# A change to a kernel

A Trainium2 kernel in raw Bass. Each change is traced through the code before it is run; then its result is given, and at the end why.

## The inputs

From the reference program:

~~~python
D_MODEL = 1024
BATCH = 1
SEQ = 256
DEPTH = 2
N_MIXERS = 4
PLE_DIM = 256
ALPHA = (2 * DEPTH) ** 0.25
BETA_INIT = (8 * DEPTH) ** -0.25
LN_EPS = 1e-5
GM_CHUNK = 128
GM_WIDTH = 2 * D_MODEL
GM_GROUPS = 8
FOX_HEADS = 16
FOX_HEAD_DIM = D_MODEL // FOX_HEADS
FOX_BLOCK = 128
GDN_HEADS = 8
GDN_DK = 128
GDN_DV = 128
GDN_CONV = 4
GDN_CHUNK = 64
SSD_INNER = 2 * D_MODEL
SSD_HEAD_DIM = 64
SSD_HEADS = SSD_INNER // SSD_HEAD_DIM
SSD_GROUPS = 4
SSD_STATE = 128
SSD_CONV = 4
SSD_CHUNK = 64
D_FF = 3584
N_EXPERTS = 8
TOP_K = 2
N_LAYERS_PER_MIXER = tuple((DEPTH - m + N_MIXERS - 1) // N_MIXERS for m in range(N_MIXERS))
N_DENSE = (DEPTH + 1) // 2
N_MOE = DEPTH // 2
kernel_name = "hybrid_interleaved_gmlp_fox_gdn_ssd_moe"
~~~

The reference program's inputs, by name, type and shape:

~~~text
x: float32 [1, 256, 1024]
p: float32 [2, 1, 256, 256]
ln_g: float32 [2, 2, 1024]
ln_b: float32 [2, 2, 1024]
gm_w_in: float32 [1, 1024, 4096]
gm_b_in: float32 [1, 4096]
gm_ln_g: float32 [1, 2048]
gm_ln_b: float32 [1, 2048]
gm_w_s: float32 [1, 8, 128, 128]
gm_b_s: float32 [1, 8, 128]
gm_w_out: float32 [1, 2048, 1024]
fox_w_in: float32 [1, 1024, 3088]
fox_b_f: float32 [1, 16]
fox_w_out: float32 [1, 1024, 1024]
gdn_w_in: float32 [0, 1024, 4112]
gdn_conv_w: float32 [0, 4, 3072]
gdn_a_log: float32 [0, 8]
gdn_dt_bias: float32 [0, 8]
gdn_norm_g: float32 [0, 128]
gdn_w_out: float32 [0, 1024, 1024]
ssd_w_in: float32 [0, 1024, 5152]
ssd_conv_w: float32 [0, 4, 3072]
ssd_conv_b: float32 [0, 3072]
ssd_dt_bias: float32 [0, 32]
ssd_a_log: float32 [0, 32]
ssd_d: float32 [0, 32]
ssd_norm_g: float32 [0, 2048]
ssd_w_out: float32 [0, 2048, 1024]
ffn_w_gate: float32 [1, 1024, 3584]
ffn_w_up: float32 [1, 1024, 3584]
ffn_w_down: float32 [1, 3584, 1024]
moe_w_router: float32 [1, 1024, 8]
moe_w_gate: float32 [1, 8, 1024, 3584]
moe_w_up: float32 [1, 8, 1024, 3584]
moe_w_down: float32 [1, 8, 3584, 1024]
ple_w_gate: float32 [2, 1024, 1024]
ple_b_gate: float32 [2, 1024]
ple_w_proj: float32 [2, 256, 1024]
~~~

## The kernel

This version passes the check below. Parts that the changes do not touch are left out, as marked.

~~~python
from contextlib import ExitStack
import concourse.bass as bass
from concourse import mybir
F32 = mybir.dt.float32
F32R = mybir.dt.float32r
BF16 = mybir.dt.bfloat16
I32 = mybir.dt.int32
ALU = mybir.AluOpType
ACT = mybir.ActivationFunctionType
AX = mybir.AxisListType.X
P = 128
# ... lines 12 to 18 stand in the diff
CUT = 64
LN_EPS = 1e-5
def build_trunk(nc, x, p, ln_g, ln_b, gm_w_in, gm_b_in, gm_ln_g, gm_ln_b, gm_w_s, gm_b_s, gm_w_out,
                fox_w_in, fox_b_f, fox_w_out, ffn_w_gate, ffn_w_up, ffn_w_down,
                moe_w_router, moe_w_gate, moe_w_up, moe_w_down, ple_w_gate, ple_b_gate, ple_w_proj, out):
    _, S, D = x.shape
    DEPTH = p.shape[0]
    PD = p.shape[3]
    T = S // P
    KD = D // P
    GW = gm_w_out.shape[1]
    GG = gm_w_s.shape[1]
    GC = GW // GG
    H = fox_b_f.shape[1]
    DH = D // H
    FA = DH + 2
    F = ffn_w_down.shape[1]
    NE = moe_w_router.shape[2]
    NJ = F // W
# ... lines 38 to 40 left out
    G_GIN = 0
    N_GIN = 2 * GW // W
# ... lines 43 to 59 stand in the diff
        return CUT if e >= BIG else CAP
# ... lines 61 to 70 stand in the diff
                if (k + 1) * len(wide) // (between + 1) == i + 1:
# ... lines 72 to 90 stand in the diff
                  (5, 0): 7, (5, 1): 8, (5, 2): 9, (5, 3): 10}
    ROWS = BIG * CAP + FEW * CUT
    TABLE = ROUNDS * ROWS
    PIECES = ((0, 0, 2), (1, 0, 2), (2, 0, 2), (3, 0, 1), (3, 1, 1), (0, 2, 1), (1, 2, 1), (2, 2, 1), (3, 2, 1))
# ... lines 95 to 97 left out
    cursor = [base]
    def at(name, shape, dt, offset=None):
        size = 4
        for n in shape[1:]:
            size *= n
        if offset is None:
            offset = cursor[0]
            cursor[0] += (size + 31) // 32 * 32
        return nc.alloc_sbuf_tensor_at(name, shape, dt, offset=offset), offset + (size + 31) // 32 * 32
# ... lines 107 to 113 stand in the diff
    hth = keep("hth", [P, KD, S], F32R)
    htl = keep("htl", [P, KD, S], F32R)
    xh, nxt = at("xh", [P, T, D], F32R, hth_at)
    xl, _ = at("xl", [P, T, D], F32R, nxt)
# ... lines 118 to 121 left out
    ln0, _ = at("ln0", [P, 4, D], F32, par_a)
    oth, nxt = at("oth", [P, KD // 2, S], F32R, par_a)
    otl, nxt = at("otl", [P, KD // 2, S], F32R, nxt)
    pn1, nxt = at("pn1", [P, T, PD], F32, nxt)
    pth1, nxt = at("pth1", [P, PD // P, S], F32R, nxt)
    assert nxt <= end_a
    pp1, nxt = at("pp1", [P, T, D], F32, par_a)
# ... lines 129 to 134 stand in the diff
    table = nc.dram_tensor("expert_rows", (TABLE + 1, D), F32)
    ple_b = keep("ple_b", [P, DEPTH, D])
# ... lines 137 to 145 left out
    upper_b, nxt = at("upper_b", [P, P], BF16, mask_at)
    ones_b, _ = at("ones_b", [P, P], BF16, mask_at + 2 * P)
# ... lines 148 to 210 left out
    u, nxt = at("u", [P, T, GW], F32, ph)
    v, nxt = at("v", [P, T, GW], F32, nxt)
    ws_raw, _ = at("ws_raw", [P, GG, P], F32, ph)
    ws_t, end = at("ws_t", [P, GG, P], F32, nxt)
    acc, nxt = at("acc", [P, T, D], F32, ph)
    bth, nxt = at("bth", [P, 4, S], F32R, nxt)
    btl, nxt = at("btl", [P, 4, S], F32R, nxt)
    ptl1, _ = at("ptl1", [P, PD // P, S], F32R, nxt + 4 * W)
    sg, nxt = at("sg", [P, T, W], F32, nxt)
    hb, nxt = at("hb", [P, T, W], F32, nxt)
    per_layer = nxt
    spare, _ = at("spare", [P, 2, 4, W], F32R, ph + 4 * T * D)
    assert ph + 4 * T * D + 4 * 8 * W == per_layer
# ... lines 224 to 232 stand in the diff
    pth, nxt = at("pth", [P, PD // P, S], F32R, nxt)
    ptl, nxt = at("ptl", [P, PD // P, S], F32R, nxt)
    turned_hb, _ = at("turned_hb", [P, 4, S], F32, nxt)
    bth2, half_pp = at("bth2", [P, 4, S], F32R, nxt)
    btl2, _ = at("btl2", [P, 4, S], F32R, half_pp)
    pp0, nxt = at("pp0", [P, T, D], F32, nxt)
    end = max(end, nxt)
    sig = acc
    q_nat, nxt = at("q_nat", [P, T, H, FA], F32, ph)
    k_nat, nxt = at("k_nat", [P, T, H, FA], F32, nxt)
    v_nat, nxt = at("v_nat", [P, T, D], F32, nxt)
    qk_t, nxt = at("qk_t", [P, 2, 2 * S], F32, nxt)
    prob, nxt = at("prob", [P, 3, 3 * P], F32, nxt)
    prob_t, nxt = at("prob_t", [P, 2, 3 * P], F32, nxt)
# ... lines 247 to 249 left out
    end = max(end, nxt + 96)
    assert end <= nc.sbuf_usable_end, (end, nc.sbuf_usable_end)
    ps = [nc.alloc_psum_tensor(f"ps{i}", [P, W], F32) for i in range(8)]
    def sem(name):
        return nc.alloc_semaphore(name)
    raw_landed = [sem(f"raw_landed{i}") for i in range(RAW)]
    raw_landed2 = [sem(f"raw_landed2_{i}") for i in range(4)]
    streams = [dict(hi=sem(f"hi_split{i}"), lo=sem(f"lo_split{i}"), used=sem(f"used{i}"),
                    tp=sem(f"tp_filled{i}"), tp_hi=sem(f"tp_hi{i}"), tp_lo=sem(f"tp_lo{i}"),
                    var=sem(f"ln_var{i}"), std=sem(f"ln_std{i}"), h=sem(f"h_ready{i}"),
                    gb=sem(f"gate_biased{i}"), gs=sem(f"gate_sigmoid{i}"))
               for i in range(2)]
# ... lines 262 to 295 left out
    down_hi = sem("down_hi")
# ... lines 297 to 333 left out
    st_copied = sem("st_copied")
    every_ready = sem("every_ready")
    gx_full = sem("gx_full")
    gx_act = sem("gx_act")
    gx_dve = sem("gx_dve")
    ring_landed = [sem(f"ring_landed{i}") for i in range(RING)]
    bt_ready = sem("bt_ready")
# ... lines 341 to 349 left out
    e_silu = sem("e_silu")
    e_hid = sem("e_hid")
# ... lines 352 to 356 left out
    def cols(w, n0, half):
        return w[half * 4 * P:(half + 1) * 4 * P, bass.ds(n0, W)].rearrange("(c p) n -> p c n", p=P)
    def rows(w, k0):
        return w[bass.ds(k0, 2 * P), :].rearrange("(c p) n -> p c n", p=P)
    def flat(t):
        return t.rearrange("p (c t) n -> p c (t n)", c=2)
    def o_chunk(p, which):
        if p < KD // 2:
            return (oth, otl)[which][:, p, :]
# ... lines 366 to 379 stand in the diff
    def _(sp):
        g = [0]
        def load(src, by_rows=False):
            n = g[0]
            g[0] += 1
            slot = n % RAW
# ... lines 386 to 406 left out
        def block_loads(first, g0, gate, up, j, skip=0):
            for n in range(skip, 4):
                wait_load(g0 + n, first + n, cols((gate, up)[n // 2], j * W, n % 2))
        def wait_load(gv, gs, src, by_rows=False):
            slot = gs % RAW
            sp.wait_ge(streams[0]["lo"], gv - RAW + 1)
            dst = flat(raw[:, slot]) if by_rows else raw[:, slot]
            sp.dma_start(dst, src).then_inc(raw_landed[slot], 16)
        def swiglu_loads(first, g0, gate, up, down, headed=False):
            block_loads(first, g0, gate, up, 0, 2 if headed else 0)
            with sp.Fori(1, NJ) as j:
                gj = sp.snap(g0 + 4 + (j - 1) * G_BLK)
                block_loads(first + 4, gj, gate, up, j)
# ... lines 420 to 426 stand in the diff
        for nb in range(2):
            for half in range(2):
# ... lines 429 to 434 left out
        load(rows(ple_w_proj[1], 0), True)
        expert_of = {}
# ... lines 437 to 471 stand in the diff
            if n == RING - 1:
                sp.wait_ge(placed, 1)
                find_experts()
        sp.wait_ge(route_ready, 1)
        with sp.If(sp.value_load(cnt_i[0:1, 0:1], min_val=0, max_val=S + CAP - CUT) > CAP):
# ... lines 477 to 489 stand in the diff
            for m in range(T):
                pieces = 2 if nb == 1 and m == T - 1 else 1
                for i in range(pieces):
                    sp.wait_ge(streams[1]["h"], 2 * T + 1 + nb * T + m + i)
                    part = slice(nb * W + i * (W // pieces), nb * W + (i + 1) * (W // pieces))
                    sp.dma_start(out[0, m * P:(m + 1) * P, part], h[:, m, part]).then_inc(out_landed, 16)
        sp.wait_ge(out_landed, 16 * (2 * T + 1))
    @block.gpsimd
    def _(pool):
# ... lines 499 to 555 left out
        def rest_lo(g, which=0):
            slot, ss = place(g, which)
            st = streams[which]
            if g:
                pool.wait_ge(st["lo"], g)
            pool.wait_ge(st["hi"], g + 1)
            pool.tensor_tensor(split[:, ss, 1], raw[:, slot], split[:, ss, 0].bitcast(F32), ALU.subtract).then_inc(st["lo"], 1)
# ... lines 563 to 589 left out
    def _(act):
        s0 = streams[0]
        def round_hi(g, which=0, times=1):
            slot, ss = place(g, which)
            st = streams[which]
            if which == 0:
                act.wait_ge(raw_landed[slot], 16 * (g // RAW + 1))
# ... lines 597 to 603 stand in the diff
        def round_at(gv, gs, rv):
            act.wait_ge(raw_landed[gs % RAW], rv * 16)
            act.wait_ge(s0["used"], gv - SPL + 1)
            nc.scalar.copy(split[:, gs % SPL, 0], raw[:, gs % RAW]).then_inc(s0["hi"], 1)
        nt = [0, 0]
        def tp_hi(dst, n=W, which=0):
            st = streams[which]
            act.wait_ge(st["tp"], nt[which] + 1)
            bank = ps[6 + nt[which] % 2]
# ... lines 613 to 616 left out
        def ln_sqrt(k, which=0, m=slice(None)):
            act.wait_ge(streams[which]["var"], k)
            nc.scalar.activation(std[:, m], var[:, m], ACT.Sqrt).then_inc(streams[which]["std"], 1)
        def stream_hi(which=0):
# ... lines 621 to 623 left out
        def norm_sqrt(k, m, which=0):
            ln_sqrt((0 if which else 1 + (k - 1) * T) + m + 1, which, slice(m, m + 1))
        def tile_hi(m, which=0):
# ... lines 627 to 694 left out
        with act.Fori(1, NJ - 1) as j:
# ... lines 696 to 698 left out
            round_at(gj + 6, g + 10, rj + ((g + 10) // RAW - (g + 4) // RAW))
# ... lines 700 to 714 stand in the diff
                nc.scalar.copy(pp[:, i // 2, i % 2 * W:(i % 2 + 1) * W], ps[banks[i]][:, :])\
# ... lines 716 to 741 left out
        def small_out(times, bank, n, tok=slice(0, S)):
# ... lines 743 to 819 left out
        for m in range(T):
            nc.scalar.copy(xh[:, m, :], h[:, m, :]).then_inc(xh_ready, 1)
        projected(G_PROJ, pp1, (4, 5, 0, 1), range(T, 2 * T))
        def gathered(done):
            for half in range(2):
                for k in range(0, KD, 2):
                    n = half * KD + k
# ... lines 827 to 833 stand in the diff
            act.wait_ge(s0["used"], ready)
            if reuse is not None:
                act.wait_ge(y_stored[b], reuse)
            if e >= BIG:
                nc.scalar.copy(y_out[:, b, 0:W], ps[5][:, :]).then_inc(y_copied, 2)
                act.wait_ge(y_copied, copied)
                for half in range(2):
                    act.dma_start(table[bass.ds(row, CUT), half * W:(half + 1) * W],
                                  y_out[half * CUT:(half + 1) * CUT, b, 0:W]).then_inc(y_stored[b], 16)
                return
            nc.scalar.copy(y_out[:, b, 0:W], ps[2][:, :]).then_inc(y_copied, 1)
            nc.scalar.copy(y_out[:, b, W:W + 2 * P], ps[3][:, 0:2 * P]).then_inc(y_copied, 1)
            act.wait_ge(y_copied, copied)
            act.dma_start(table[bass.ds(row, CAP), 0:3 * 2 * P], y_out[0:CAP, b, :]).then_inc(y_stored[b], 16)
            act.dma_start(table[bass.ds(row, CAP), 3 * 2 * P:D].rearrange("(g p) n -> p g n", g=3),
                          y_out[CAP:P, b, :].rearrange("p (g n) -> p g n", g=3)).then_inc(y_stored[b], 16)
        def experts(r, blocks=range(NB)):
            used0, full0, store0, copy0, row0, hid0 = [0 if r is None else act.snap(r * n)
# ... lines 852 to 873 stand in the diff
                    act.wait_ge(st_full, full0 + 1)
                    nc.scalar.copy(sel_t[0:CUT, :], ps[6][0:CUT, 0:S]).then_inc(st_copied, 1)
# ... lines 876 to 883 left out
        with act.If(most > CAP):
# ... lines 885 to 896 left out
            for b in range(2):
                act.wait_ge(y_stored[b], 32 * (4 * ROUNDS - b))
        with act.If(most <= CAP):
# ... lines 900 to 908 stand in the diff
        tile_hi(1, 1)
        ple(1, 0, 3, 4)
    @block.vector
    def _(dve):
        s0 = streams[0]
        step = [0, 0]
        def seq(ins, which=0):
# ... lines 916 to 919 left out
        def rest_lo(g, which=0, times=1):
            slot, ss = place(g, which)
            st = streams[which]
            dve.wait_ge(st["hi"], g + 1)
            nc.vector.tensor_tensor(split[:, ss, 1], raw[:, slot], split[:, ss, 0].bitcast(F32), ALU.subtract)\
                .then_inc(st["lo"], times)
# ... lines 926 to 930 left out
        def tp_lo(dst, hi, n=W, which=0):
# ... lines 932 to 939 left out
        def stream_lo(q, m, which=0):
            tp_lo(stream_t(htl, q, m), stream_t(hth, q, m), W, which)
        def ln_var(n_stats, which=0):
# ... lines 943 to 946 left out
        def ln_rstd(k, which=0, m=slice(None)):
# ... lines 948 to 953 left out
        def centre(t, m, part, gain, which=0):
# ... lines 955 to 959 left out
        def acc_stats(m, half, which=0):
            seq(nc.vector.bn_stats(stats[:, m, half, :], acc[:, m, half * W:(half + 1) * W]), which)
        def norm(k, total, par, n, which=0, meanwhile=None):
            for m in range(T):
                if m > 0 and which == 1:
                    stream_lo(0, m - 1, which)
                total(m, 0)
                if m > 0 and which == 0:
                    stream_lo(0, m - 1, which)
                if m > 0 and which == 1:
                    stream_lo(1, m - 1, which)
                acc_stats(m, 0, which)
                if m > 0 and which == 0:
                    stream_lo(1, m - 1, which)
                total(m, 1)
# ... lines 975 to 982 left out
                for half in range(2):
                    part = slice(half * W, (half + 1) * W)
# ... lines 985 to 1083 left out
        rest_lo(G_FFN, times=2)
# ... lines 1085 to 1149 left out
        for i in range(2 * T):
            part_in(i, (NJ - 2) * (2 * T - 1), g_last + 4, 4 + i % 2)
# ... lines 1152 to 1162 stand in the diff
        def ple(which, g0, pp, last):
            st = streams[which]
            if which == 1:
                dve.wait_ge(st["lo"], 2)
            for nb in range(2):
# ... lines 1168 to 1171 left out
                def bias(m, i=0, pieces=1):
                    n = W // pieces
                    part = slice(nb * W + i * n, nb * W + (i + 1) * n)
# ... lines 1175 to 1385 left out
        def add_weighted(m, half, bank):
            part = acc[:, m, half * W:(half + 1) * W]
            return nc.vector.scalar_tensor_tensor(out=part, in0=ps[bank][:, :], scalar=wcur[:, m:m + 1], in1=part,
                                                  op0=ALU.mult, op1=ALU.add)
        def add_rows(i, again):
# ... lines 1391 to 1394 left out
            nc.vector.scalar_tensor_tensor(out=acc[:, m, :], in0=rows_in[:, i % 3, :], scalar=w_top[:, k, m:m + 1],
                                           in1=acc[:, m, :], op0=ALU.mult, op1=ALU.add).then_inc(rows_added, 1)
# ... lines 1397 to 1435 stand in the diff
                hidden(b)
                turn_hidden(b)
                if (e, j) == (NE - 1, SEL_J):
                    if r is not None:
                        dve.wait_ge(st_full, full0)
# ... lines 1441 to 1452 left out
        with dve.If(most > CAP):
# ... lines 1454 to 1471 left out
            dve.wait_ge(acc_init, 3 * T)
            for i in range(2 * T):
# ... lines 1474 to 1483 stand in the diff
            seq(add_weighted(m, half, LAST_BANKS[2 * m + half]), 1)
        norm(1, last_total, par_b, 1, 1)
        ple(1, 0, pp1, 4)
    @block.tensor
    def _(pe):
        s0 = streams[0]
        def mm(o, a, b, start, stop):
            return nc.tensor.matmul(o, a, b, start=start, stop=stop)
# ... lines 1492 to 1497 left out
        def turn(srcs, which=0):
            st = streams[which]
            n = nt[which]
            if n >= 2:
                pe.wait_ge(st["tp_lo"], n - 1)
            for c, src in enumerate(srcs):
                last = nc.tensor.transpose(ps[6 + n % 2][:, c * P:(c + 1) * P], src, ident[:, :])
            last.then_inc(st["tp"], 1)
            nt[which] += 1
        def turned(which=0):
# ... lines 1508 to 1510 left out
        def cols_granules(g, banks, st=s0, g_of=None, fresh=None, between=None):
# ... lines 1512 to 1524 left out
        def cols_by_tile(g, banks, fresh, st=s0, offset=0, between=None):
# ... lines 1526 to 1540 left out
        def rows_granule(g, ah, al, k0, first, final, banks=(0, 1, 2, 3)):
# ... lines 1542 to 1579 left out
        def keep_busy(bank, n, wide=False):
# ... lines 1581 to 1640 left out
        def turn_half(q, which=0):
# ... lines 1642 to 1645 left out
        def turn_tile(m, which=0, between=None):
# ... lines 1647 to 1655 left out
        def down(gv, gs, n0, between=None):
            pe.wait_ge(s0["lo"], gv + 2)
            for i in range(2 * T):
                m, half = i // 2, i % 2
                if i == 2 and between is not None:
                    between()
                if i >= 2:
                    pe.wait_ge(part_added, n0 + (i - 1))
                for kk in range(4):
                    tok = slice(m * P, (m + 1) * P)
                    last = mm3(ps[4 + i % 2][:, :], bth[:, kk, tok], btl[:, kk, tok], (gs + kk // 2) % SPL,
                               2 * (kk % 2) + half, kk == 0, kk == 3)
                if i < 2 * T - 1:
                    last.then_inc(part_full, 1)
                else:
                    last.then_inc(s0["used"], 2)
# ... lines 1672 to 1677 left out
        def dense_block(j, gj, between=None):
# ... lines 1679 to 1690 left out
        dense_block(NJ - 1, g + 4 + (NJ - 2) * G_BLK, turn_last)
        for m in range(T):
# ... lines 1693 to 1699 stand in the diff
                    if i:
                        pe.wait_ge(s0["lo"] if kk else down_lo, gd + 1 if kk else 1)
# ... lines 1702 to 1707 left out
        def ple(which, g0, fresh, between=None):
# ... lines 1709 to 1728 left out
        rows_granule(G_PLE, pth, ptl, 0, True, True, banks=(4, 5, 0, 1))
# ... lines 1730 to 1732 left out
        def small(bank, n, wsh, wsl, fresh, tiles=range(T)):
# ... lines 1734 to 1743 left out
        def small_turn(bank, n, times, tiles=range(T)):
# ... lines 1745 to 1889 left out
        rows_granule(G_PROJ, pth1, ptl1, 0, True, True, banks=(4, 5, 0, 1))
# ... lines 1891 to 1931 left out
        def experts(r):
            land0, hid0, copy0, sel0, gx0 = [0 if r is None else pe.snap(r * n)
# ... lines 1934 to 1992 stand in the diff
                    last = nc.tensor.transpose(ps[6][0:CAP, m * P:(m + 1) * P], sel[:, m, :], ident[:, :])
                last.then_inc(st_full, 1)
            for b in range(NB + 1):
                if b < NB:
                    if b == 0:
                        pe.wait_ge(gx_act, gx0 + (KD // 2 if r is None else KD))
                        pe.wait_ge(gx_dve, gx0 + (KD // 2 if r is None else KD))
                    elif block_before(b) is not None and (r is not None or b > 1):
                        pe.wait_ge(e_hid, hid0 + (block_before(b) + 1))
                    if b == 1:
                        pe.wait_ge(gx_act, gx0 + KD)
                        pe.wait_ge(gx_dve, gx0 + KD)
# ... lines 2005 to 2012 stand in the diff
                        pe.wait_ge(y_copied, copy0 + 2 * (FINISHED.index(e - 1) + 1))
# ... lines 2014 to 2024 stand in the diff
            turn_tile(0, 1, lambda: keep_busy(3, 10))
            keep_busy(3, 4)
            ple(1, 0, 0, lambda: turn_tile(1, 1))
        keep_busy(7, 20)
        gather(0, 1, T)
        experts(None)
# ... lines 2031 to 2042 stand in the diff
        "moe_w_router", "moe_w_gate", "moe_w_up", "moe_w_down", "ple_w_gate", "ple_b_gate", "ple_w_proj"]
# ... lines 2044 to 2059 left out
~~~

## The check

Each version is built for the chip and then run in the instruction-level simulator with its race detector on. The run must end, and the outputs must be finite and agree with the reference within bounds. A version can fail by a data race, a semaphore race, a deadlock, NaN or inf, wrong values, a read of memory that it has not written, or a refusal by the build. The simulator fills memory that was never written with NaN and refuses most reads of bytes that still belong to an earlier tile. The race detector takes semaphore waits and drains, with what follows from them, as order. Queue order serves between TensorE's matmuls and transposes, except in the row-tile case below; on another engine it does not order a compute instruction's write after an earlier compute instruction's read, whatever the distance. It also counts as data races, when nothing orders them, two engines on one PSUM bank and 32-partition quadrant, reads included; two matmuls from different row tiles of one tiling mode into one bank and quadrant; and two Pool instructions in which different Q7 cores both read or both write the same 16 partitions, the cores being counted from each operand's start partition. A wait on an engine's compute instruction covers its earlier compute instructions. Most reads of SBUF or PSUM bytes last written under another tensor's name are refused, padding included.

## Change 1, to the kernel above

~~~diff
--- before.py
+++ after.py
@@ -12,7 +12,8 @@
 W = 512
 RAW = 6
 SPL = 3
-RING = 14
+RING = 16
+PANEL = 896
 CAP = 96
 G3 = 32
 FEW = 2
@@ -43,17 +44,24 @@
     G_GOUT = G_GIN + 2 * N_GIN
     G_FFN = G_GOUT + GW // (2 * P)
     G_BLK = 6
-    G_PLE = G_FFN + G_BLK * NJ
+    G_DENSE = G_BLK * NJ
+    G_PLE = G_FFN + G_DENSE
     G_FIN = G_PLE + 5
     N_FIN = 3 * D // W
     G_FOUT = G_FIN + 2 * N_FIN
     G_PROJ = G_FOUT + D // (2 * P)
     G_MOE = G_PROJ + 1
-    G_EXP = G_BLK * NJ
-    CYC = NE * G_EXP // RING
+    NPAN = F // PANEL
+    QTR = PANEL // 4
+    CH = PANEL // P
+    SLOT = 2 * PANEL
+    X_BLK = 12
+    N_RING = NE * NPAN * X_BLK
+    CYC = N_RING // RING
     ROUNDS = -(-S // CAP)
     NQ = CAP * 4
-    assert G_EXP % RING == 0 and RING == RAW + 2 * SPL + 2 and ROUNDS * CAP >= S and CAP == 3 * G3
+    assert N_RING % RING == 0 and F % PANEL == 0 and QTR == CH * G3 and RING * SLOT == (RAW + 2 * SPL + 2) * 4 * W
+    assert ROUNDS * CAP >= S and CAP == 3 * G3
     BIG = NE - FEW
     assert CUT == 2 * G3
     def cut_to(e):
@@ -61,10 +69,10 @@
     def first_row(e):
         return e * CAP if e < BIG else BIG * CAP + (e - BIG) * CUT
     def block_order():
-        wide = [(e, j) for e in range(1, BIG) for j in range(NJ)]
-        few = [(e, j) for e in range(BIG, NE) for j in range(NJ)]
-        between = len(few) - (NJ - 1)
-        order = [(0, j) for j in range(NJ)]
+        wide = [(e, j) for e in range(1, BIG) for j in range(NPAN)]
+        few = [(e, j) for e in range(BIG, NE) for j in range(NPAN)]
+        between = len(few) - (NPAN - 1)
+        order = [(0, j) for j in range(NPAN)]
         for i, block in enumerate(wide):
             order.append(block)
             for k in range(between):
@@ -72,19 +80,20 @@
                     order.append(few[k])
         return order + few[between:]
     ORDER = block_order()
-    FINISHED = [e for e, j in ORDER if j == NJ - 1]
-    assert len(ORDER) == NE * NJ and FINISHED[-1] == NE - 1
+    FINISHED = [e for e, j in ORDER if j == NPAN - 1]
+    assert len(ORDER) == NE * NPAN and FINISHED[-1] == NE - 1
     def narrow(b):
         return ORDER[b][0] >= BIG
     def block_before(b):
         same = [a for a in range(b) if narrow(a) == narrow(b)]
         return same[-1] if same else None
-    RING_SLOT = (4, 5, 0, 1, 2, 3, 8, 9, 10, 11, 6, 7, 12, 13)
     GX_BANK = (6, 7, 4, 5, 0, 1, 6, 7, 4, 0, 6, 7, 4, 0, 6, 7)
-    def hid_bank(r, b, i):
-        return (3, 5)[i] if r is None and b == 0 else i
-    SEL_J = 2
-    ADD_AT = {len(ORDER) - 4: (0,), len(ORDER) - 3: (1,), len(ORDER) - 2: (2, 3)}
+    def hid_banks(r, b):
+        if narrow(b):
+            return (1, 4)
+        return (1, 3, 5) if r is None and b == 0 else (0, 6, 7)
+    SEL_J = 1
+    ADD_AT = {len(ORDER) - 2: (0, 1), len(ORDER) - 1: (2, 3)}
     LAST_BANKS = (4, 6, 0, 1)
     FIN_COLS = (0, 2, 4, 1, 3, 5)
     STEP_AFTER = {(3, 1): 0, (3, 2): 1, (3, 3): 2, (4, 0): 3, (4, 1): 4, (4, 2): 5, (4, 3): 6,
@@ -107,7 +116,8 @@
     def keep(name, shape, dt=F32):
         return at(name, shape, dt)[0]
     h = keep("h", [P, T, D])
-    ring, _ = at("ring", [P, RING, 4, W], F32, cursor[0])
+    ring_at = cursor[0]
+    ring, _ = at("ring", [P, RING, SLOT], F32, ring_at)
     raw = keep("raw", [P, RAW, 4, W])
     split = keep("split", [P, SPL, 2, 4, W], F32R)
     hth_at = cursor[0]
@@ -129,6 +139,7 @@
     zeros, nxt = at("zeros", [P, W // 2], F32, nxt)
     sel, nxt = at("sel", [P, T, CAP], F32, nxt)
     sel_t, nxt = at("sel_t", [P, S], F32, nxt)
+    m_bt, nxt = at("m_bt", [P, 2, 3, CH, G3], F32, nxt)
     assert nxt <= end_a
     y_last, nxt = at("y_last", [P, D], F32, par_b_at)
     y_out, _ = at("y_out", [P, 2, 3 * 2 * P], F32, par_b_at)
@@ -224,9 +235,8 @@
     end = max(end, nxt)
     xt, nxt = at("xt", [P, 2, KD, NQ], F32, ph + 4 * T * D)
     rows_in, _ = at("rows_in", [P, 3, D], F32, ph + 4 * T * D)
-    m_sg, m_nxt = at("m_sg", [P, NQ], F32, nxt)
-    m_hb, m_nxt = at("m_hb", [P, NQ], F32, m_nxt)
-    m_bt, m_nxt = at("m_bt", [P, 2, 4, 3, G3], F32, m_nxt)
+    m_sg, m_nxt = at("m_sg", [P, 3, QTR], F32, nxt)
+    m_hb, m_nxt = at("m_hb", [P, 3, QTR], F32, m_nxt)
     every, e_nxt = at("every", [P, T, NE, CAP], F32R, nxt)
     end = max(end, m_nxt, e_nxt)
     pn0, nxt = at("pn0", [P, T, PD], F32, per_layer)
@@ -366,14 +376,23 @@
         return (hth, htl)[which][:, p, :]
     def place(g, which):
         return (g, (g + 1) % SPL) if which else (g % RAW, g % SPL)
-    NB = NE * NJ
-    N_RING = NE * G_EXP
+    NB = NE * NPAN
     def gu_at(b):
-        return G_BLK * b - 2 if b else 0
+        return X_BLK * b - 4 if b else 0
     def down_at(b):
-        return G_BLK * b + 8 if b < NB - 1 else N_RING - 2
-    USED_TAIL = G_MOE + (NE - 1) * G_EXP
-    USED_ALL = G_MOE + ROUNDS * NE * G_EXP
+        return X_BLK * b + 16 if b < NB - 1 else N_RING - 4
+    def rows_used(c):
+        return ((c + 1) * D - 1) // SLOT + 1
+    def rows_freed(c):
+        return (c + 1) * D // SLOT if c < CH - 1 else 4
+    def last_slot(end):
+        return (end - ring_at - 1) // (4 * SLOT)
+    def used_last(end):
+        return G_MOE + N_RING - RING + last_slot(end) + 1
+    USED_MOE = G_MOE + N_RING
+    USED_ALL = G_MOE + ROUNDS * N_RING
+    RAW_END = [ring_at + (i + 1) * 4 * 4 * W for i in range(RAW)]
+    SPLIT_END = [RAW_END[-1] + (i + 1) * 2 * 4 * 4 * W for i in range(SPL)]
     whole = ExitStack()
     block = whole.enter_context(nc.Block())
     @block.sync
@@ -420,7 +439,8 @@
                 for k in range(2):
                     wait_load(gj + 4 + k, first + 8 + k, rows(down, (j - 1) * W + k * 2 * P), True)
             for k in range(2):
-                wait_load(g0 + G_EXP - 2 + k, first + G_EXP - 2 + k, rows(down, (NJ - 1) * W + k * 2 * P), True)
+                n = G_BLK * NJ - 2 + k
+                wait_load(g0 + n, first + n, rows(down, (NJ - 1) * W + k * 2 * P), True)
         swiglu_loads(G_FFN, G_FFN, ffn_w_gate[0], ffn_w_up[0], ffn_w_down[0])
         g[0] = G_PLE
         load(rows(ple_w_proj[0], 0), True)
@@ -437,35 +457,43 @@
         def find_experts():
             for e in range(1, NE):
                 expert_of[e] = sp.value_load(expert_i[0:1, e:e + 1], min_val=0, max_val=NE - 1)
-        def expert_cols(w, e, j, half):
+        def expert_cols(w, e, j, i):
+            k0 = i * 2 * P
             if e == 0:
-                return cols(w[0, 0], j * W, half)
-            part = w[0, bass.ds(expert_of[e], 1), half * 4 * P:(half + 1) * 4 * P, j * W:(j + 1) * W]
+                return w[0, 0, k0:k0 + 2 * P, j * PANEL:(j + 1) * PANEL].rearrange("(c p) n -> p c n", p=P)
+            part = w[0, bass.ds(expert_of[e], 1), k0:k0 + 2 * P, j * PANEL:(j + 1) * PANEL]
             return part.rearrange("e (c p) n -> p (e c) n", p=P)
-        def expert_rows(w, e, j, k):
-            k0 = j * W + k * 2 * P
-            if e == 0:
-                return rows(w[0, 0], k0)
-            part = w[0, bass.ds(expert_of[e], 1), k0:k0 + 2 * P, :]
-            return part.rearrange("e (c p) n -> p (e c) n", p=P)
+        def expert_rows(w, e, j, i):
+            part = w[0, 0:1] if e == 0 else w[0, bass.ds(expert_of[e], 1)]
+            part = part[:, j * PANEL:(j + 1) * PANEL, :].rearrange("e (p c) n -> p e (c n)", p=P)
+            return part[:, :, i * SLOT:(i + 1) * SLOT]
         def ring_load(n):
-            slot, landed = RING_SLOT[n % RING], ring_landed[n % RING]
-            for b in range(max(0, n // G_BLK - 1), min(NB, n // G_BLK + 2)):
+            slot, landed = n % RING, ring_landed[n % RING]
+            for b in range(max(0, n // X_BLK - 2), min(NB, n // X_BLK + 2)):
                 e, j = ORDER[b]
-                for k in range(4):
-                    if n == gu_at(b) + k:
-                        w = (moe_w_gate, moe_w_up)[k % 2]
-                        sp.dma_start(ring[:, slot], expert_cols(w, e, j, k // 2)).then_inc(landed, 16)
-                for k in range(2):
-                    if n == down_at(b) + k:
-                        sp.dma_start(flat(ring[:, slot]), expert_rows(moe_w_down, e, j, k)).then_inc(landed, 16)
+                for i in range(8):
+                    if n == gu_at(b) + i:
+                        w = (moe_w_gate, moe_w_up)[i % 2]
+                        sp.dma_start(ring[:, slot].rearrange("p (c n) -> p c n", c=2),
+                                     expert_cols(w, e, j, i // 2)).then_inc(landed, 16)
+                for i in range(4):
+                    if n == down_at(b) + i:
+                        sp.dma_start(ring[:, slot:slot + 1], expert_rows(moe_w_down, e, j, i)).then_inc(landed, 16)
+        def ring_space(n):
+            start, end = ring_at + n * 4 * SLOT, ring_at + (n + 1) * 4 * SLOT
+            held = [g for g in range(G_MOE - RAW, G_MOE)
+                    if start < RAW_END[g % RAW] and end > RAW_END[g % RAW] - 4 * 4 * W]
+            if held:
+                sp.wait_ge(streams[0]["lo"], max(held) + 1)
+            held = [g for g in range(G_MOE - SPL, G_MOE)
+                    if start < SPLIT_END[g % SPL] and end > SPLIT_END[g % SPL] - 2 * 4 * 4 * W]
+            if held:
+                sp.wait_ge(streams[0]["used"], max(held) + 1)
+            if end > SPLIT_END[-1]:
+                sp.wait_ge(gx_full, 2 * KD)
         for n in range(N_RING):
-            if n < RAW:
-                sp.wait_ge(streams[0]["lo"], G_MOE - RAW + 1 + n)
-            elif n < RING - 2:
-                sp.wait_ge(streams[0]["used"], G_MOE - (1 if n < RING - 4 else 0))
-            elif n < RING:
-                sp.wait_ge(gx_full, 2 * KD)
+            if n < RING:
+                ring_space(n)
             else:
                 sp.wait_ge(streams[0]["used"], G_MOE + n - RING + 1)
             ring_load(n)
@@ -477,13 +505,13 @@
             for r in range(1, ROUNDS):
                 find_experts()
                 for n in range(N_RING):
-                    if n == RING - 2:
+                    if n == last_slot(SPLIT_END[-1]):
                         sp.wait_ge(gx_full, (r + 1) * (2 * KD))
                     sp.wait_ge(streams[0]["used"], G_MOE + r * N_RING + n - RING + 1)
                     ring_load(n)
             sp.wait_ge(streams[0]["used"], USED_ALL)
         for n in range(4):
-            sp.wait_ge(streams[0]["used"], USED_TAIL + G_EXP - RING + RING_SLOT.index(n) + 1)
+            sp.wait_ge(streams[0]["used"], used_last(RAW_END[n]))
             sp.dma_start(raw[:, n], cols(ple_w_gate[1], n // 2 * W, n % 2))\
                 .then_inc(raw_landed2[n], 16)
         for nb in range(2):
@@ -597,7 +625,7 @@
             else:
                 act.wait_ge(raw_landed2[g], 16)
             if which and g < SPL:
-                act.wait_ge(s0["used"], USED_TAIL + G_EXP - RING + RING_SLOT.index(RAW + 2 * ss) + 2)
+                act.wait_ge(s0["used"], used_last(SPLIT_END[ss]))
             if g >= SPL:
                 act.wait_ge(st["used"], g - SPL + 1)
             nc.scalar.copy(split[:, ss, 0], raw[:, slot]).then_inc(st["hi"], times)
@@ -700,15 +728,15 @@
         g_last = g + 4 + (NJ - 2) * G_BLK
         assert g_last % SPL == (g + 4) % SPL and g_last % RAW == (g + 4) % RAW
         dense_block(NJ - 1, g_last, (g + 4) // RAW + NJ - 1)
-        round_hi(g + G_EXP - 2)
+        round_hi(g + G_DENSE - 2)
         act.wait_ge(hb_lo, NJ - 1)
         for m in range(T):
             tp_hi(bth2[:, :, m * P:(m + 1) * P])
-        act.wait_ge(raw_landed[(g + G_EXP - 1) % RAW], 16 * ((g + G_EXP - 1) // RAW + 1))
-        act.wait_ge(s0["used"], g + G_EXP - SPL)
+        act.wait_ge(raw_landed[(g + G_DENSE - 1) % RAW], 16 * ((g + G_DENSE - 1) // RAW + 1))
+        act.wait_ge(s0["used"], g + G_DENSE - SPL)
         for i in range(2):
-            nc.scalar.copy(split[:, (g + G_EXP - 1) % SPL, 0, 2 * i:2 * i + 2, :],
-                           raw[:, (g + G_EXP - 1) % RAW, 2 * i:2 * i + 2, :]).then_inc(s0["hi"] if i else down_hi, 1)
+            nc.scalar.copy(split[:, (g + G_DENSE - 1) % SPL, 0, 2 * i:2 * i + 2, :],
+                           raw[:, (g + G_DENSE - 1) % RAW, 2 * i:2 * i + 2, :]).then_inc(s0["hi"] if i else down_hi, 1)
         def projected(g, pp, banks, of=range(2 * T)):
             for i in of:
                 act.wait_ge(s0["used"], g + 1)
@@ -827,7 +855,7 @@
                     act.wait_ge(gx_full, done * (2 * KD) + (n + 1))
                     nc.scalar.copy(xt[:, half, k, :], ps[GX_BANK[n]][:, 0:NQ]).then_inc(gx_act, 1)
         def unfold_last():
-            act.wait_ge(s0["used"], USED_TAIL + G_EXP)
+            act.wait_ge(s0["used"], USED_MOE)
             nc.scalar.copy(y_last[0:CUT, 0:W], ps[5][0:CUT, :]).then_inc(last_low, 1)
         def store(e, ready, reuse, copied, row):
             b = FINISHED.index(e) % 2
@@ -852,22 +880,17 @@
                                                        for n in (N_RING, 1, 32 * NE // 2, 2 * NE, ROWS, NB)]
             for b in blocks:
                 e, j = ORDER[b]
-                act.wait_ge(s0["used"], used0 + (G_MOE + gu_at(b) + 4))
+                act.wait_ge(s0["used"], used0 + (G_MOE + gu_at(b) + 8))
                 if (r is None and b == 1) or (b and narrow(b) != narrow(b - 1)):
                     act.wait_ge(e_hid, hid0 + b)
-                if narrow(b):
-                    nc.scalar.activation(m_sg[:, 0:2 * P].rearrange("p (q n) -> p q n", n=P),
-                                         ps[4][:, :].rearrange("p (q x) -> p q x", x=2 * P)[:, :, 0:P],
-                                         ACT.Silu).then_inc(e_silu, 2)
-                else:
-                    nc.scalar.activation(m_sg[:, 0:2 * P].rearrange("p (q n) -> p q n", n=P),
-                                         ps[hid_bank(r, b, 0)][:, :].rearrange("p (q x) -> p q x", x=2 * P)[:, :, 0:P],
-                                         ACT.Silu).then_inc(e_silu, 1)
-                    nc.scalar.activation(m_sg[:, 2 * P:NQ], ps[hid_bank(r, b, 1)][:, 0:P], ACT.Silu).then_inc(e_silu, 1)
-                if b and ORDER[b - 1][1] == NJ - 1:
+                banks = hid_banks(r, b)
+                for q, bank in enumerate(banks):
+                    nc.scalar.activation(m_sg[:, q, :], ps[bank][:, 0:QTR], ACT.Silu)\
+                        .then_inc(e_silu, 4 - len(banks) if q == len(banks) - 1 else 1)
+                if b and ORDER[b - 1][1] == NPAN - 1:
                     done = ORDER[b - 1][0]
                     n = FINISHED.index(done)
-                    store(done, used0 + (G_MOE + down_at(b - 1) + 2),
+                    store(done, used0 + (G_MOE + down_at(b - 1) + 4),
                           None if r is None and n < 2 else store0 + 32 * (n // 2),
                           copy0 + 2 * (n + 1), row0 + (1 + first_row(done)))
                 if (e, j) == (NE - 1, SEL_J + 1):
@@ -900,9 +923,9 @@
             experts(None, [NB - 1])
         for b in range(2):
             act.wait_ge(y_stored[b], 32 * (4 - b))
+        unfold_last()
         for n in range(SPL):
             round_hi(n, 1)
-        unfold_last()
         norm_sqrt(1, 0, 1)
         tile_hi(0, 1)
         norm_sqrt(1, 1, 1)
@@ -1152,11 +1175,11 @@
             if i == 1:
                 for m in range(T):
                     tp_lo(btl2[:, :, m * P:(m + 1) * P], bth2[:, :, m * P:(m + 1) * P])
-        ss = (g + G_EXP - 1) % SPL
+        ss = (g + G_DENSE - 1) % SPL
         for i in range(2):
-            dve.wait_ge(s0["hi"] if i else down_hi, g + G_EXP if i else 1)
+            dve.wait_ge(s0["hi"] if i else down_hi, g + G_DENSE if i else 1)
             nc.vector.tensor_tensor(split[:, ss, 1, 2 * i:2 * i + 2, :],
-                                    raw[:, (g + G_EXP - 1) % RAW, 2 * i:2 * i + 2, :],
+                                    raw[:, (g + G_DENSE - 1) % RAW, 2 * i:2 * i + 2, :],
                                     split[:, ss, 0, 2 * i:2 * i + 2, :].bitcast(F32), ALU.subtract)\
                 .then_inc(s0["lo"] if i else down_lo, 1)
         rest_lo(G_PLE)
@@ -1397,39 +1420,29 @@
         def weights(e):
             nc.vector.tensor_copy(wcur[:, :], comb[:, :, e])
         def experts(r, blocks=range(NB)):
-            silu0, hid0, full0 = [0 if r is None else dve.snap(r * n) for n in (2 * NB, NB, 1)]
+            silu0, hid0, full0 = [0 if r is None else dve.snap(r * n) for n in (3 * NB, NB, 1)]
             def hidden(b):
                 if r is not None or b:
                     dve.wait_ge(bt_ready, hid0 + b)
-                if narrow(b):
-                    dve.wait_ge(e_silu, silu0 + (2 * b + 2))
-                    nc.vector.tensor_tensor(m_hb[:, 0:2 * P].rearrange("p (q n) -> p q n", n=P),
-                                            ps[4][:, :].rearrange("p (q x) -> p q x", x=2 * P)[:, :, P:2 * P],
-                                            m_sg[:, 0:2 * P].rearrange("p (q n) -> p q n", n=P), ALU.mult)\
-                        .then_inc(e_hid, 1)
-                    return
-                dve.wait_ge(e_silu, silu0 + (2 * b + 1))
-                nc.vector.tensor_tensor(m_hb[:, 0:2 * P].rearrange("p (q n) -> p q n", n=P),
-                                        ps[hid_bank(r, b, 0)][:, :].rearrange("p (q x) -> p q x", x=2 * P)[:, :, P:2 * P],
-                                        m_sg[:, 0:2 * P].rearrange("p (q n) -> p q n", n=P), ALU.mult)
-                dve.wait_ge(e_silu, silu0 + (2 * b + 2))
-                nc.vector.tensor_tensor(m_hb[:, 2 * P:NQ], ps[hid_bank(r, b, 1)][:, P:2 * P], m_sg[:, 2 * P:NQ], ALU.mult)\
-                    .then_inc(e_hid, 1)
+                banks = hid_banks(r, b)
+                for q, bank in enumerate(banks):
+                    last = q == len(banks) - 1
+                    dve.wait_ge(e_silu, silu0 + (3 * b + (3 if last else q + 1)))
+                    ins = nc.vector.tensor_tensor(m_hb[:, q, :], ps[bank][:, QTR:2 * QTR], m_sg[:, q, :], ALU.mult)
+                    if last:
+                        ins.then_inc(e_hid, 1)
+            def turn(b, s, groups, t, q):
+                tokens, feats = slice(t * G3, (t + 1) * G3), slice(s * G3, (s + 1) * G3)
+                part = m_hb[tokens, q:q + 1, :].rearrange("p q (n c) -> p (q c) n", c=CH)
+                return nc.vector.transpose(m_bt[feats, b % 2, groups, :, :], part)
             def turn_hidden(b):
                 dve.wait_ge(e_hid, hid0 + (b + 1))
-                if narrow(b):
+                for q in range(len(hid_banks(r, b))):
                     for t in range(4):
-                        blocks = m_hb[t * G3:(t + 1) * G3, 0:2 * P].rearrange("p (c s n) -> p c s n", s=4, n=G3)
-                        for s in range(4):
-                            last = nc.vector.transpose(
-                                m_bt[s * G3:(s + 1) * G3, b % 2, t // 2 * 2:t // 2 * 2 + 2, t % 2, :],
-                                blocks[:, :, s, :])
-                    last.then_inc(bt_ready, 1)
-                    return
-                for q in range(4):
-                    blocks = m_hb[q * G3:(q + 1) * G3, :].rearrange("p (c s n) -> p c s n", s=4, n=G3)
-                    for s in range(4):
-                        last = nc.vector.transpose(m_bt[s * G3:(s + 1) * G3, b % 2, q, :, :], blocks[:, :, s, :])
+                        if narrow(b):
+                            last = turn(b, t // 2 * 2 + q, t % 2, t, q)
+                        else:
+                            last = turn(b, q if t < 3 else 3, t if t < 3 else q, t, q)
                 last.then_inc(bt_ready, 1)
             for b in blocks:
                 e, j = ORDER[b]
@@ -1474,10 +1487,8 @@
                 add_rows(i, 1)
         with dve.If(most <= CAP):
             experts(None, [NB - 1])
-        rest_lo(0, 1)
-        rest_lo(1, 1)
         dve.wait_ge(rows_added, 2 * T)
-        dve.wait_ge(s0["used"], USED_TAIL + G_EXP)
+        dve.wait_ge(s0["used"], USED_MOE)
         nc.vector.tensor_copy(y_last[0:CUT, W:D], ps[5][CUT:P, :]).then_inc(last_high, 1)
         def last_total(m, half):
             dve.wait_ge(last_full, 2 * m + half + 1)
@@ -1693,7 +1704,7 @@
             pe.wait_ge(s0["tp_lo"], nt[0] - T + m + 1)
             tok = slice(m * P, (m + 1) * P)
             for i in range(2):
-                gd = g + G_EXP - 2 + i
+                gd = g + G_DENSE - 2 + i
                 if i == 0:
                     pe.wait_ge(s0["lo"], gd + 1)
                 for kk in range(2):
@@ -1934,59 +1945,51 @@
                                              for n in (16 * CYC, NB, 2 * NE, 1, KD)]
             def landed(n):
                 pe.wait_ge(ring_landed[n % RING], land0 + 16 * (n // RING + 1))
-                return RING_SLOT[n % RING]
+                return n % RING
             def gate_up(b):
                 e = ORDER[b][0]
-                for half in range(2):
-                    slot = landed(gu_at(b) + 2 * half)
-                    assert landed(gu_at(b) + 2 * half + 1) == slot + 1
-                    for c in range(4):
-                        k = 4 * half + c
-                        if narrow(b):
+                banks = hid_banks(r, b)
+                for i in range(4):
+                    slot = landed(gu_at(b) + 2 * i)
+                    assert landed(gu_at(b) + 2 * i + 1) == slot + 1
+                    for c in range(2):
+                        k = 2 * i + c
+                        for q, bank in enumerate(banks):
                             for t in range(4):
-                                tok = e % 4 * CAP + t % 2 * G3
-                                n0 = t // 2 * 2 * P
-                                both = ring[:, slot:slot + 2, c, n0:n0 + 2 * P]
-                                last = mm(ps[4][t * G3:(t + 1) * G3, :].rearrange("p (q x n) -> p q x n", q=2, x=2),
-                                          xt[:, e // 4, k, tok:tok + G3],
-                                          both.rearrange("p x (q n) -> p q x n", q=2), k == 0, k == KD - 1)
-                            continue
+                                if narrow(b):
+                                    grp, quarter = t % 2, t // 2 * 2 + q
+                                else:
+                                    grp, quarter = (t, q) if t < 3 else (q, 3)
+                                tok = e % 4 * CAP + grp * G3
+                                n0 = c * PANEL + quarter * QTR
+                                last = mm(ps[bank][t * G3:(t + 1) * G3, 0:2 * QTR].rearrange("p (x n) -> p x n", x=2),
+                                          xt[:, e // 4, k, tok:tok + G3], ring[:, slot:slot + 2, n0:n0 + QTR],
+                                          k == 0, k == KD - 1)
+                    last.then_inc(s0["used"], 2)
+            def down(b):
+                pe.wait_ge(bt_ready, hid0 + (b + 1))
+                j = ORDER[b][1]
+                got = 0
+                first = down_at(b) % RING
+                for c in range(CH):
+                    while got < rows_used(c):
+                        assert landed(down_at(b) + got) == first + got
+                        got += 1
+                    row = ring[:, first:first + 4].rearrange("p s n -> p (s n)")[:, c * D:(c + 1) * D]
+                    if narrow(b):
+                        for t in range(4):
+                            last = mm(ps[5][t * G3:(t + 1) * G3, :], m_bt[:, b % 2, t % 2, c, :],
+                                      row[:, t // 2 * W:(t // 2 + 1) * W], j == 0 and c == 0,
+                                      j == NPAN - 1 and c == CH - 1)
+                    else:
                         for t, q, n in PIECES:
                             grp, n0 = (t, q) if t < 3 else (q, 3)
-                            tok = e % 4 * CAP + grp * G3
-                            o = ps[hid_bank(r, b, q // 2)][t * G3:(t + 1) * G3, q % 2 * 2 * P:(q % 2 + n) * 2 * P]
-                            both = ring[:, slot:slot + 2, c, n0 * P:(n0 + n) * P]
-                            last = mm(o.rearrange("p (q x n) -> p q x n", q=n, x=2), xt[:, e // 4, k, tok:tok + G3],
-                                      both.rearrange("p x (q n) -> p q x n", q=n), k == 0 and q != 1,
-                                      k == KD - 1 and (n == 2 or q != 0))
-                    last.then_inc(s0["used"], 2)
-            def narrow_down(b):
-                j = ORDER[b][1]
-                for i in range(2):
-                    slot = landed(down_at(b) + i)
-                    for kk in range(2):
-                        c = 2 * i + kk
-                        for t in range(4):
-                            last = mm(ps[5][t * G3:(t + 1) * G3, :], m_bt[:, b % 2, c, t % 2, :],
-                                      ring[:, slot, 2 * kk + t // 2, :], j == 0 and c == 0, j == NJ - 1 and c == 3)
-                    last.then_inc(s0["used"], 1)
-            def down(b):
-                pe.wait_ge(bt_ready, hid0 + (b + 1))
-                if narrow(b):
-                    narrow_down(b)
-                    return
-                j = ORDER[b][1]
-                for i in range(2):
-                    slot = landed(down_at(b) + i)
-                    for kk in range(2):
-                        c = 2 * i + kk
-                        for t, q, n in PIECES:
-                            grp, n0 = (t, q) if t < 3 else (q, 3)
-                            tok = m_bt[:, b % 2, grp, c, :] if c < 3 else m_bt[:, b % 2, 3, grp, :]
-                            last = mm(ps[2 + q // 2][t * G3:(t + 1) * G3, q % 2 * 2 * P:(q % 2 + n) * 2 * P], tok,
-                                      ring[:, slot, 2 * kk + n0 // 2, n0 % 2 * 2 * P:(n0 % 2 + n) * 2 * P],
-                                      j == 0 and c == 0 and q != 1, j == NJ - 1 and c == 3 and (n == 2 or q != 0))
-                    last.then_inc(s0["used"], 1)
+                            last = mm(ps[2 + q // 2][t * G3:(t + 1) * G3, q % 2 * 2 * P:(q % 2 + n) * 2 * P],
+                                      m_bt[:, b % 2, grp, c, :], row[:, n0 * 2 * P:(n0 + n) * 2 * P],
+                                      j == 0 and c == 0 and q != 1, j == NPAN - 1 and c == CH - 1 and (n == 2 or q != 0))
+                    freed = rows_freed(c) - (rows_freed(c - 1) if c else 0)
+                    if freed:
+                        last.then_inc(s0["used"], freed)
             def select_turn():
                 pe.wait_ge(sel_ready, sel0 + 1)
                 for m in range(T):
@@ -2005,8 +2008,6 @@
                     gate_up(b)
                     if ORDER[b] == (NE - 1, SEL_J + 1):
                         select_turn()
-                    if ORDER[b] == (NE - 1, SEL_J + 2):
-                        pe.wait_ge(st_copied, sel0 + 1)
                 if b:
                     e, j = ORDER[b - 1]
                     if j == 0 and e not in (0, BIG):
@@ -2014,11 +2015,12 @@
                     elif j == 0 and r is not None:
                         pe.wait_ge(y_copied, copy0)
                     down(b - 1)
-        def last_stage():
+        def last_stage(sel_done):
             for m in range(T):
                 for half in range(2):
                     if m == 0:
                         pe.wait_ge((last_low, last_high)[half], 1)
+                        pe.wait_ge(st_copied, sel_done)
                     scatter_last(LAST_BANKS[2 * m + half], m, half).then_inc(last_full, 1)
             n_h[0] = nt[1] = 0
             keep_busy(7, 60)
@@ -2031,12 +2033,12 @@
         pe.wait_ge(route_ready, 1)
         most = pe.value_load(cnt_i[0:1, 0:1], min_val=0, max_val=S + CAP - CUT)
         with pe.If(most <= CAP):
-            last_stage()
+            last_stage(1)
         with pe.If(most > CAP):
             with pe.Fori(1, ROUNDS) as r:
                 gather(r, pe.snap(r * 2 + 1), pe.snap((r + 1) * T))
                 experts(r)
-            last_stage()
+            last_stage(ROUNDS)
     whole.close()
 _INS = ["x", "p", "ln_g", "ln_b", "gm_w_in", "gm_b_in", "gm_ln_g", "gm_ln_b", "gm_w_s", "gm_b_s", "gm_w_out",
         "fox_w_in", "fox_b_f", "fox_w_out", "ffn_w_gate", "ffn_w_up", "ffn_w_down",
~~~

### Trace

1. Hunks in order.
- Constants: `RING` 14→16, `PANEL = 896`, `SLOT` 1792 floats; `X_BLK = 12`, `N_RING`, `CYC`, orders over `NPAN`; `hid_banks`, `SEL_J = 1`, `ADD_AT`.
- Buffers: `ring` reshaped; `m_bt` moves after `sel_t`; `m_sg`, `m_hb` become `[P, 3, QTR]`.
- Ring index helpers, `used_last`, `USED_MOE`, `RAW_END`, `SPLIT_END`.
- SP: new `expert_cols`, `expert_rows`, `ring_load`, `ring_space`, tail waits on `used`.
- ACT: tail `used` wait; `G_DENSE` rename; one silu per bank; `store` count; `unfold_last()` moves before `round_hi(n, 1)`.
- DVE: `G_DENSE`; new `hidden`, `turn`, `turn_hidden`; `rest_lo(0, 1)` and `rest_lo(1, 1)` removed from the tail.
- PE: new `gate_up`, `down`; the `st_copied` wait moves into `last_stage(sel_done)`.

2. Sizes. F/PANEL = 3584/896 = 4, so NB = 32 and N_RING = 8·4·12 = 384; 384 % 16 = 0. QTR = 224 = 7·32, CH = 7. Ring bytes per partition: 16·1792·4 = 114688, and (6+6+2)·2048·4 = 114688. The asserts hold.

3. Does moved `m_bt` fit below `end_a`? Counting from `pp1`, if `zeros` follows it directly: 8192 + 1024 + 768 + 1024 + 5376 = 16384, which equals the size of `ln0` at the same base. The definition of `end_a` is left out. The sum lands exactly on a plausible region, and no overflow shows.

4. Ring numbering. Block 0 gate/up is 0..7, block 1 is 8..15, `down_at(0)` = 16..19, block 2 is 20..27, `down_at(1)` = 28..31. At the end, block 31 gate/up is 368..375, `down_at(30)` = 376..379, `down_at(31)` = 380..383. PE issues gate_up(b), then down(b-1), the same order. The search `n // X_BLK - 2` to `n // X_BLK + 1` covers n = 16 (b = 0) and n = 380 (b = 31). Down bases are multiples of 4 modulo 16, so four slots never wrap, and gate/up pairs start even. `landed` sees consecutive slots.

5. Down rows. Row (p c) of a panel is p·7+c. For c = 0..6 `rows_used` gives 1,2,2,3,3,4,4, and `rows_freed` gives 0,1,1,2,2,3,4. Chunk c ends at (c+1)·1024 floats: at c = 1, 2048 > 1792, so one slot is free. `used` rises by 4 per block, and no slot is freed before its last reader.

6. Feature mapping. `m_hb[tokens, q, n*7+c]` is transposed into partition s·32+n at chunk c; the row is s·224+7n+c, matching the "(p c)" load. Wide t = 3 has s = 3 with group q, and `gate_up` uses quarter 3 with group q. Narrow uses quarter t//2·2+q and group t%2 on both sides. The values agree.

7. PSUM. A gate/up group occupies 448 of 512 floats in one bank and one quadrant per t, with start only at k == 0, one group per zero region. Different t are column tiles on different quadrants, which the Trainium skill's PSUM page says may be cleared independently. Narrow banks (1, 4), first block (1, 3, 5), later wide banks (0, 6, 7). Block 1 waits for both gx counters at KD before touching 0, 6 and 7. Block 7 is the first narrow one, after those counters. No collision.

8. Silu counts. Wide adds 1+1+1; narrow adds 1+2. DVE waits 3b+1, 3b+2, 3b+3, or for narrow 3b+1 and 3b+3. Every wait is reachable, and snap uses 3·NB. For kind changes ACT waits `e_hid`; otherwise the PE wait on `block_before` guards `m_sg`.

9. Selection turn. Wide blocks end at index 28; (7,1), (7,2), (7,3) are 29, 30, 31. `select_turn` follows gate_up(30), before which PE waited for hidden 29, which follows DVE's read of banks 6 and 7 for block 28. ACT copies at block 31. `last_stage` waits `st_copied` for 1 or ROUNDS before using bank 6. The displaced wait is replaced.

10. Initial ring space. Slot 13 covers bytes 93184..100352 and passes SPLIT_END at 98304, so SP waits `gx_full` 16; its `held` rules cover raw and split. Slots 0..7 serve block 0's gate/up without that wait, and PE runs `gather(0, 1, T)` before `experts(None)`, so the gather does not wait for ring slots. Closed as far as the printed lines go.

11. Tail reuse. RAW_END[0..3] fall in slots 1, 2, 3, 4, so SP waits for counts G_MOE+370..373, which gate_up(31) supplies. SPLIT_END falls in slots 9, 11, 13. ACT additionally waits `USED_MOE` through `unfold_last()`. ACT's `round_hi(0..2, 1)` then raises stream 1 `hi` to 3.

12. Who now makes the low halves of stream 1? Before, DVE ran `rest_lo(0, 1)` and `rest_lo(1, 1)`, each writing `split[:, ss, 1]` and incrementing `st["lo"]` by 1. No added line makes these calls. The hunk is 10 lines to 8, and offsets show nothing else changed: +13 before it, +11 at the next hunk. The Pool section has offset +28 on both sides, so it is unchanged.

13. Could unseen Pool lines supply granules 0 and 1? Pool has `rest_lo(g, which)`. If it already served 0 and 1, then in the passing version Pool and DVE would both write split slots 1 and 2 (place: (g+1) % 3), each after only `hi`, an unordered double write that the check refuses. So the passing version had DVE as their only source. A Pool call for g = 2 waits `pool.wait_ge(st["lo"], g)`, that is 2, and cannot help.

14. The consumer: after `norm(1, ...)`, DVE runs `ple(1, 0, pp1, 4)`, whose first act is `if which == 1: dve.wait_ge(st["lo"], 2)`. Nothing between the removed lines and this wait raises stream 1 `lo`; `norm` is called without `meanwhile`, and its printed body calls only `stream_lo`, statistics and totals. Hidden `rest_lo` calls within the nb loop come after the wait. The count stays at 0, that wait can never be met, the final gated sum is never made, and SP never sees `streams[1]["h"]` reach its last values.

15. Weighing. Ring counts, banks, mapping and the moved `st_copied` wait close on printed lines. The removed pair of `lo` increments does not: the wait for 2 has no remaining source. This is certain on every schedule if the hidden lines are as deduced in step 13. No earlier race was found. The forecast is a hang at the second `ple`; the residual doubt is the unprinted Pool section.

Verdict before the run: it deadlocks (chance of passing: 17 in 100).

### Result

The version deadlocked.

~~~text
DeadlockException: Deadlock detected!
simulate(): machine quiescent with 33 timeline(s) still parked — deadlock:
  core 0 I-16588: parked on SemWait { wait: SyncWait { sync_type: semaphore, id: 122, ant_name: Some("lo_split1"), wait_mode: sem_ge_imm, wait_value: Some(1), wait_reg: None }, receive_overhead_ns: 29 }
  core 0 I-22186: parked on SemWait { wait: SyncWait { sync_type: semaphore, id: 96, ant_name: Some("barrier_Pool_Activation_PE_DVE_SP_gather"), wait_mode: sem_ge_imm, wait_value: Some(4), wait_reg: None }, receive_overhead_ns: 8 }
  core 0 I-4872: parked on SemWait { wait: SyncWait { sync_type: semaphore, id: 129, ant_name: Some("h_ready1"), wait_mode: sem_ge_imm, wait_value: Some(5), wait_reg: None }, receive_overhead_ns: 0 }
  core 0 I-6221: parked on SemWait { wait: SyncWait { sync_type: semaphore, id: 124, ant_name: Some("tp_filled1"), wait_mode: sem_ge_imm, wait_value: Some(3), wait_reg: None }, receive_overhead_ns: 8 }
  core 0 
~~~

## Trying a fix

Steps 12 to 14 found this fault. The message's `lo_split1` wait for 1 is likely PE's; `tp_filled1` at 3 and `h_ready1` at 5 stall behind it. The message is cut before any DVE wait. DVE must again make both low halves, here after its `y_last` copy.

~~~diff
--- before.py
+++ after.py
@@ -1491,4 +1491,6 @@
         dve.wait_ge(s0["used"], USED_MOE)
         nc.vector.tensor_copy(y_last[0:CUT, W:D], ps[5][CUT:P, :]).then_inc(last_high, 1)
+        rest_lo(0, 1)
+        rest_lo(1, 1)
         def last_total(m, half):
             dve.wait_ge(last_full, 2 * m + half + 1)
~~~

The two calls raise stream 1 `lo` to 2. Each waits for `hi`, which ACT raises after `unfold_last()`, the raw landing and the ring's release, so no cycle forms and the overlaid split bytes are free. Placed after the `y_last` copy, they mirror ACT's new order and leave `last_high` independent of them. Buffers and counts stay as they are. The risk is a race or wrong value elsewhere that the hang hid. Chance of passing: 88 in 100.

The patched version passed the check.

The pass confirms that the two calls after the `y_last` copy supply the count and the low halves; the patched version was not run on a chip. It cures the fault by restoring the two deleted calls, and keeps the rest of the change. Vector waits for both granules' `hi` before the norm's first total, as it did before the change. "The message is cut before any DVE wait" rests on the semaphores and values of the parked waits: the message names no engine for them. "DVE must again make both" is too strong: Pool's `rest_lo(g, which=0)` takes stream 1 too. No second place shows this slip.

## Why change 1 failed

The deciding rule comes from the code: a `wait_ge` needs increments that reach its value. Before the change the two deleted calls were themselves the protection, giving both the data and the count. No schedule supplies the missing increments, so a chip would hang as well (not run). The Trainium skill's page on debugging hangs names unsatisfiable semaphore waits as a usual cause.

The trace in hindsight. Steps 12 to 14 decided it, from the removed calls to `dve.wait_ge(st["lo"], 2)`. Step 9 is false in "ACT copies at block 31": the test is `(NE - 1, SEL_J + 1)`, which is (7, 2), index 30. Step 8's "otherwise" misses block 1 of the first round, where TensorE skips the `block_before` wait and ScalarE's own `e_hid` wait, under `r is None and b == 1`, guards `m_sg`. Step 3's limit `end_a` and step 14's body of `norm` rested partly on left-out lines, while the line numbers do put `zeros` directly after `pp1`; step 13 inferred the unprinted Pool section from offsets and the race rule. Its "each after only `hi`" is false for a Pool call on granule 1, which would also wait for `lo` to reach 1; that wait would not order it against Vector's call for granule 1, so the inference stands. The parked wait for 1 shows that nothing had raised stream 1's `lo` when the machine stopped. The message is cut off, but ScalarE's parked `tp_filled1` wait for 3 shows that Vector, whose last `stream_lo` calls in `norm` need that tile's `tp_hi`, had not reached its own wait for 2. The patched version's pass supports the ring, bank and layout steps, for the simulator only.

To carry over. When a change removes calls that raise a semaphore, list every wait on that semaphore, including those at the head of the next phase on the same engine, and check that the remaining increments reach its value without themselves depending on that wait. If the calls also wrote a buffer, find what writes it now.
